# A change to a kernel

A Trainium2 kernel in raw Bass. Each change is traced through the code before it is run; then its result is given, and at the end why.

## The inputs

From the reference program:

~~~python
D_MODEL = 1024
BATCH = 1
SEQ = 256
DEPTH = 2
DEC_BATCH = 8
DEC_SEQ = 1
PAST_LEN = 2048
PAGE_SIZE = 128
N_HEADS = 16
HEAD_DIM = 64
WINDOWS = (128, 512, 2048)
DILATIONS = (1, 4, 16)
N_DGROUPS = 3
BAND = 128
N_BUCKETS = 32
MAX_DISTANCE = 2048
POOL_WINDOWS = (2, 4, 8, 16)
POOL_CH = D_MODEL // 4
POOL_STATE = max(POOL_WINDOWS) - 1
N_EGROUPS = 4
EXPERTS_PER_GROUP = 4
N_EXPERTS = N_EGROUPS * EXPERTS_PER_GROUP
TOP_K = 2
D_EXPERT = D_MODEL // 2
MOE_BLOCK = 1024
N_ATT = (DEPTH + 1) // 2
N_POOL = DEPTH // 2
RMS_EPS = 1e-6
NEG = -1e30
kernel_name = 'hybrid_dilated_pool_hmoe_step'
_drawn_inputs = setup_inputs
def setup_inputs(seed: int = 0) -> dict:
    key = jax.random.key(seed)
    ks = jax.random.split(key, 24)
    def nrm(k, shape, s=1.0):
        return s * jax.random.normal(k, shape, jnp.float32)
    def gain(k, shape):
        return 1.0 + 0.02 * jax.random.normal(k, shape, jnp.float32)
    qkv_cols = N_DGROUPS * 3 * N_HEADS * HEAD_DIM
    hd = N_HEADS * HEAD_DIM
    return {
        'x_prompt': nrm(ks[0], (BATCH, SEQ, D_MODEL)),
        'x_sample': nrm(ks[1], (DEC_BATCH, DEC_SEQ, D_MODEL)),
        'cache_kv_w128': nrm(ks[2], (N_ATT, DEC_BATCH, min(WINDOWS[0], PAST_LEN), 2, N_HEADS, HEAD_DIM)),
        'cache_kv_w512': nrm(ks[3], (N_ATT, DEC_BATCH, min(WINDOWS[1], PAST_LEN), 2, N_HEADS, HEAD_DIM)),
        'cache_kv_w2048': nrm(ks[4], (N_ATT, DEC_BATCH, min(WINDOWS[2], PAST_LEN), 2, N_HEADS, HEAD_DIM)),
        'state_pool': nrm(ks[5], (N_POOL, DEC_BATCH, POOL_STATE, D_MODEL)),
        'w_qkv': nrm(ks[6], (N_ATT, D_MODEL, qkv_cols), D_MODEL ** -0.5),
        'q_norm': gain(ks[7], (N_ATT, N_DGROUPS, HEAD_DIM)),
        'k_norm': gain(ks[8], (N_ATT, N_DGROUPS, HEAD_DIM)),
        'w_o': nrm(ks[9], (N_ATT, hd, D_MODEL), hd ** -0.5),
        'rel_bias': nrm(ks[10], (N_BUCKETS, N_DGROUPS * N_HEADS), 0.1),
        'attn_norm': gain(ks[11], (N_ATT, D_MODEL)),
        'pool_norm': gain(ks[12], (N_POOL, D_MODEL)),
        'pool_w': nrm(ks[13], (N_POOL, len(POOL_WINDOWS), POOL_CH, POOL_CH), POOL_CH ** -0.5),
        'pool_b': nrm(ks[14], (N_POOL, D_MODEL), 0.01),
        'pool_scale': gain(ks[15], (N_POOL, D_MODEL)),
        'ffn_norm': gain(ks[16], (DEPTH, D_MODEL)),
        'router_group_w': nrm(ks[17], (DEPTH, D_MODEL, N_EGROUPS), D_MODEL ** -0.5),
        'router_group_b': nrm(ks[18], (DEPTH, N_EGROUPS), 0.01),
        'router_expert_w': nrm(ks[19], (DEPTH, D_MODEL, N_EXPERTS), D_MODEL ** -0.5),
        'router_expert_b': nrm(ks[20], (DEPTH, N_EXPERTS), 0.01),
        'w_gate': nrm(ks[21], (DEPTH, N_EXPERTS, D_MODEL, D_EXPERT), D_MODEL ** -0.5),
        'w_up': nrm(ks[22], (DEPTH, N_EXPERTS, D_MODEL, D_EXPERT), D_MODEL ** -0.5),
        'w_down': nrm(ks[23], (DEPTH, N_EXPERTS, D_EXPERT, D_MODEL), D_EXPERT ** -0.5),
    }
def setup_inputs(seed=0):
    import zlib
    import numpy as np
    out = dict(_drawn_inputs(seed))
    spreads = {}
    factors = {'q_norm': 3.537,
     'k_norm': 3.595,
     'attn_norm': 2.818,
     'pool_b': 4.857,
     'pool_scale': 11.793,
     'router_expert_b': 19.989,
     'pool_norm': 2.909,
     'ffn_norm': 5.045,
     'router_group_b': 8.0}
    for name, (base, spread) in spreads.items():
        noise = np.random.default_rng([zlib.crc32(name.encode()), seed]).standard_normal(out[name].shape)
        drawn = base * np.exp(spread * noise) if base else spread * noise
        out[name] = __import__('jax').numpy.asarray(drawn.astype(out[name].dtype))
    for name, factor in factors.items():
        out[name] = (out[name] * factor).astype(out[name].dtype)
    return out
~~~

## The kernel

This version passes the check below. Parts that the changes do not touch are left out, as marked.

~~~python
from contextlib import ExitStack
import concourse.bass as bass
from concourse import mybir
ALU = mybir.AluOpType
ACT = mybir.ActivationFunctionType
F32 = mybir.dt.float32
I32 = mybir.dt.int32
AX_X = mybir.AxisListType.X
ds = bass.ds
P = 128
DILATIONS = (1, 4, 16)
WINDOWS = (128, 512, 2048)
POOL_WINDOWS = (2, 4, 8, 16)
NEG = -1e30
RMS_EPS = 1e-6
class Chain:
    def __init__(self, eng, sem):
        self.eng, self.sem, self.base, self.k, self.i, self.per = eng, sem, 0, 0, 0, 0
    def __call__(self, instruction):
        instruction.then_inc(self.sem, 1)
        self.k += 1
        self.eng.wait_ge(self.sem, self.i * self.per + (self.base + self.k))
    def enter(self, i, per, first=0):
        self.base += self.k - first * per
        self.k, self.i, self.per = 0, i, per
    def leave(self, end):
        assert self.k == self.per, (self.k, self.per)
        self.base += end * self.per
        self.k, self.i, self.per = 0, 0, 0
def build(nc, x_prompt, x_sample, cache_w128, cache_w512, cache_w2048, state_pool, w_qkv, q_norm,
# ... lines 31 to 34 left out
    _, SEQ, D = x_prompt.shape
    NS = x_sample.shape[0]
    T = SEQ + NS
    KT = D // P
    G = len(WINDOWS)
    NB, GH = rel_bias.shape
    H = GH // G
    HD = D // H
    PAIRS = H // 2
    BH = NS * H
    NE = w_gate.shape[1]
    FT = w_gate.shape[3] // P
    NG = router_group_w.shape[2]
    EPG = NE // NG
    NR = NG + NE
    LAYERS = w_gate.shape[0]
    STATE = state_pool.shape[2]
    BV = 3 * P
    CW = 512
    SLOT = KT * CW
    TPC = CW // P
    NZ = 3 * KT
    NQK = 2 * KT
    CHUNKS = G * NZ // TPC
    caches = (cache_w128, cache_w512, cache_w2048)
    kv_p, kv_s = (kv128_p, kv512_p, kv2048_p), (kv128_s, kv512_s, kv2048_s)
    HALF = NS // 2
    CAP = 64
    NP = NE // 2
    MAX_ROUNDS = LAYERS * NP * -(-T // CAP)
    assert SEQ == 2 * P and BH == P and KT * P == D and LAYERS == 2 and NZ // TPC == 6
    qkvs_dram = nc.dram_tensor("qkv_of_samples", [NS, 3, G, D], F32, kind="Internal").ap()
    bias_dram = nc.dram_tensor("bias_by_distance", [H, G, BV], F32, kind="Internal").ap()
    with ExitStack() as ctx:
        def sb(name, shape):
            return ctx.enter_context(nc.sbuf_tensor(name, shape, F32))
        def sem(name):
            return ctx.enter_context(nc.semaphore(name))
# ... lines 73 to 80 left out
        blockones = sb("blockones", [P, P])
        epsc = sb("epsc", [P, 1])
        NVEC = 6 * KT + 2 * G
        vec_rows = sb("vec_rows", [NVEC, P])
# ... lines 85 to 93 left out
        rstd = sb("rstd", [P, 2, T])
        small = sb("small", [P, 64])
        tri = sb("tri", [P, P])
        slot_no = sb("slot_no", [P, CAP])
        rounds_f = sb("rounds_f", [P, LAYERS, NP + 1])
        rounds_i = ctx.enter_context(nc.sbuf_tensor("rounds_i", [1, LAYERS * (NP + 1)], I32))
        same_head = sb("same_head", [BH, H])
        def slot(s):
            if s < 4:
                return ring_lo[:, s * SLOT:(s + 1) * SLOT]
            return region_a[:, (s - 4) * SLOT:(s - 3) * SLOT]
        qk = region_a[:, 0:G * 2 * KT * T].rearrange("p (g w k t) -> p g w k t", g=G, w=2, k=KT)
        v_tok = region_a[:, G * 2 * KT * T:].rearrange("p (b g c) -> p b g c", b=2, g=G)
        def cut(start, shape, region=scratch):
            n = 1
            for s in shape:
                n *= s
            assert start + n <= region.shape[1], (start, n)
            names = "abcd"[:len(shape)]
            v = region[:, start:start + n]
            if len(shape) > 1:
                v = v.rearrange(f"p ({' '.join(names)}) -> p {' '.join(names)}",
                                **{c: s for c, s in zip(names, shape)})
            return v
        x_tok = cut(0, (3, D))
        sq = cut(4352, (KT, T))
        bucket_p = cut(6528, (G, BV))
        bias_rows = cut(7680, (G, BV))
        zn = cut(0, (4, T))
        zsq = cut(4 * T, (2, T))
        zr = cut(6 * T, (2, T))
        zri = cut(8 * T, (2, T))
        k_tok = cut(8192, (D,)), cut(3072, (D,))
        s_keys = cut(10240, (G, BH))
        q_rep = cut(7168, (D,)), cut(9216, (D,))
        qkv_s = cut(4096, (3, D))
        v_new = cut(0, (G, D))
        o_own = cut(3072, (D,))
        s_rows = cut(4096, (G, P + 1))
        p_masked = cut(4608, (2, G, BH))
        qk_new = cut(9472, (2, G, HD))
        qk_prod = cut(5760, (G, HD))
        p_newm = cut(5952, (G, NS))
        p_newT = cut(5984, (G, BH))
        q_st = cut(6400, (2, G, SEQ))
        k_st = cut(7936, (2, G, SEQ))
        v_st = cut(0, (2, 2, G * P))
        probs = cut(1536, (2, 9 * P))
        probsT = cut(3840, (2, 9 * P))
        bias_t = ring_lo[:, 3 * SLOT:3 * SLOT + 4 * G * SEQ].rearrange("p (n g k) -> p n g k", n=4, g=G)
        u_tok = cut(0, (3, D))
        u_slots = cut(3072, (KT, P))
        silu = cut(4096, (FT * P,))
        hid = cut(4608, (FT, 2, CAP))
        y_pair = cut(5120, (D,))
        pick = cut(6144, (3, P))
        pick_gate = cut(6528, (3, P))
        place = cut(6912, (T,))
        logits = cut(7200, (3, NR))
        rt = cut(7264, (16, 3, NE))
        chosen = cut(8032, (3, NE))
# ... lines 155 to 161 left out
        PAD = POOL_WINDOWS[-1]
        A0 = 2 * SLOT
        pw = cut(A0, (KT, D // 4), region_a)
        inv_count = cut(A0 + 2048, (4, SEQ), region_a)
        state = cut(A0 + 3072, (D,), region_a)
        state_sum = cut(A0 + 4096, (4, NS), region_a)
        ext = cut(A0 + 4128, (2, 2, PAD + SEQ), region_a)
        pool_z = cut(A0 + 5216, (KT, T), region_a)
        pool_tok = cut(A0 + 7328, (D,), region_a)
        ybuf = cut(A0 + 8352, (2, T), region_a)
        zs_tmp = cut(A0 + 8880, (2, NS), region_a)
        bank = [ctx.enter_context(nc.psum_tensor(f"bank{n}", [P, 512], F32)) for n in range(8)]
        spread_bank = [bank[n] for n in (2, 3, 6, 7)]
        z_bank = [bank[n] for n in (0, 1, 6, 7)]
        x_landed, consts_landed, vecs_landed = sem("x_landed"), sem("consts_landed"), sem("vecs_landed")
        cache_copied = sem("cache_copied")
        ring_full = [sem(f"ring_full{n}") for n in range(6)]
        dve_own, pool_own = sem("dve_own"), sem("pool_own")
        setup_done, vecs_turned, bias_made = sem("setup_done"), sem("vecs_turned"), sem("bias_made")
        bias_copied, bias_stored = sem("bias_copied"), sem("bias_stored")
        x_turned, h_filled = sem("x_turned"), sem("h_filled")
        squares_ready, sums_ready = sem("squares_ready"), sem("sums_ready")
        root_ready, u_ready = sem("root_ready"), sem("u_ready")
        z_ready, zsq_ready, zsum_ready = sem("z_ready"), sem("zsq_ready"), sem("zsum_ready")
        zroot_ready, zn_ready, zn_kept = sem("zroot_ready"), sem("zn_ready"), sem("zn_kept")
        z_turned, z_stored, tokens_sent = sem("z_turned"), sem("z_stored"), sem("tokens_sent")
        q_rep_landed = [sem(f"q_rep_landed{n}") for n in range(2)]
        k_landed = [sem(f"k_landed{n}") for n in range(4)]
        q_sent, rows_sent, scored, o_own_ready, o_made = sem("q_sent"), sem("rows_sent"), sem("scored"), sem("o_own_ready"), sem("o_made")
        qk_new_landed, v_new_landed = sem("qk_new_landed"), sem("v_new_landed")
        s_turned = sem("s_turned")
        s_rows_ready, s_exp_ready, p_ready = sem("s_rows_ready"), sem("s_exp_ready"), sem("p_ready")
        p_turned, p_keys_ready = sem("p_turned"), sem("p_keys_ready")
        pv_s_ready, sample_done = sem("pv_s_ready"), sem("sample_done")
        qk_staged, v_staged = sem("qk_staged"), sem("v_staged")
        bias_landed = [sem(f"bias_landed{n}") for n in range(4)]
        scores_ready, biased, exps_ready = sem("scores_ready"), sem("biased"), sem("exps_ready")
        probs_ready, pt_ready = sem("probs_ready"), sem("pt_ready")
        pt_copied_dve, pt_copied_act = sem("pt_copied_dve"), sem("pt_copied_act")
        pv_ready, o_copied = sem("pv_ready"), sem("o_copied")
        wo_ready, wo_added = sem("wo_ready"), sem("wo_added")
        u_turned, u_tok_dve, u_tok_act = sem("u_turned"), sem("u_tok_dve"), sem("u_tok_act")
        rounds_ready, pick_ready, shifted = sem("rounds_ready"), sem("pick_ready"), sem("shifted")
        gathered, slots_dve, slots_act = sem("gathered"), sem("slots_dve"), sem("slots_act")
        place_made, place_ready, y_half, y_copied = sem("place_made"), sem("place_ready"), sem("y_half"), sem("y_copied")
        spread, spread_added, layer_added = sem("spread"), sem("spread_added"), sem("layer_added")
        logits_made, router_arg, router_exp = sem("logits_made"), sem("router_arg"), sem("router_exp")
        chosen_ready, positions_made = sem("chosen_ready"), sem("positions_made")
        up_ready = [sem("up_ready_even"), sem("up_ready_odd")]
        silu_ready, hid_rows_ready = sem("silu_ready"), sem("hid_rows_ready")
        hid_turned, hid_ready = sem("hid_turned"), sem("hid_ready")
# ... lines 213 to 218 left out
        ATTN_G, POOL_G, FFN_G, POOL_B, POOL_S = 0, KT, (2 * KT, 3 * KT), 4 * KT, 5 * KT
        QK_G = 6 * KT
        N_CONSTS = 11 + 2 * LAYERS
        SENT_PER_G = 4
        RING_KV = CHUNKS // 3
        RING_WO = RING_KV + 2
# ... lines 225 to 231 left out
        SLOTS = ((2, 3, 4), (5, 0, 1))
        FIRST_USES = (RING_WO + 1, RING_WO + 1, RING_WO, 0, 0, 0)
        def norm_sums(pe, n):
            pe.wait_ge(squares_ready, n + 1)
            for k in range(KT):
                last = nc.tensor.matmul(bank[7][:, 0:T], ones[:], sq[:, k, :], start=(k == 0), stop=(k == KT - 1))
            last.then_inc(sums_ready, 1)
        def norm_root(act_e, n, h_done, count):
            act_e.wait_ge(h_done, count)
            nc.scalar.activation(sq[:, :, :], hT[:], ACT.Square).then_inc(squares_ready, 1)
            act_e.wait_ge(sums_ready, n + 1)
            nc.scalar.activation(rstd[:, 0, :], bank[7][:, 0:T], ACT.Sqrt, bias=epsc[:, 0:1], scale=1.0 / D).then_inc(root_ready, 1)
        def norm_apply(dve, chain, n, gain):
            dve.wait_ge(root_ready, n + 1)
            chain(nc.vector.reciprocal(rstd[:, 1, :], rstd[:, 0, :]))
            for k in range(KT):
                last = nc.vector.scalar_tensor_tensor(out=uT[:, k, :], in0=hT[:, k, :], scalar=vecs[:, gain + k:gain + k + 1],
                                                      in1=rstd[:, 1, :], op0=ALU.mult, op1=ALU.mult)
            last.then_inc(u_ready, 1)
        def all_rounds(eng, layer, one_round, pair_start=None, chain=None):
            eng.wait_ge(rounds_ready, layer + 1)
            with eng.Fori(0, NP) as p:
                first, end = (eng.value_load(rounds_i[0:1, ds(p + (layer * (NP + 1) + n), 1)], min_val=n, max_val=MAX_ROUNDS)
                              for n in range(2))
                if pair_start is not None:
                    chain.enter(p, 2)
                    pair_start(layer, p)
                with eng.Fori(first, end) as q:
                    one_round(q, p)
            if chain is not None:
                chain.leave(NP)
        @block.sync
        def _(sp):
            sp.dma_start(x_tok[:, 0:2, :], x_prompt[0].rearrange("(b p) c -> p b c", p=P)).then_inc(x_landed, 16)
            sp.dma_start(x_tok[0:NS, 2, :], x_sample[:, 0, :]).then_inc(x_landed, 16)
            PIECES = (1, 4, 16)
            moved = []
            for src, out, n in zip(caches, kv_s, PIECES):
                m = (src.shape[2] - 1) * 2 * D
                moved.append([v[0].rearrange("b l w h e -> b (l w h e)")[:, at:at + m].rearrange("b (n x y) -> b n x y", n=n, x=16)
                              for v, at in ((out, 0), (src, 2 * D))])
            def move(g, b, n):
                views = []
                for v in moved[g]:
                    v = v[b] if isinstance(b, int) else v[ds(b, 1)].rearrange("a n x y -> (a n) x y")
                    views.append(v[n] if isinstance(n, int) else v[ds(n, 1)].rearrange("a x y -> (a x) y"))
                sp.dma_start(views[0], views[1]).then_inc(cache_copied, 16)
            N_PIECES = NS * sum(PIECES)
            IN_QKV = 9
# ... lines 281 to 283 left out
            for b in range(5):
                move(0, b, 0)
            sp.wait_ge(bias_stored, 16)
            for b in range(5, NS):
                move(0, b, 0)
            for n in range(PIECES[1]):
                move(1, 0, n)
            with sp.Fori(1, CHUNKS // 3) as r:
                for c in range(3):
                    sp.wait_ge(z_ready, r * (3 * TPC) + (c - 2) * TPC)
                    sp.dma_start(slot(c).rearrange("p (k n) -> p k n", k=KT),
                                 qkv_chunks[ds(r * 3 + c, 1)].rearrange("a p k n -> p (a k) n")).then_inc(ring_full[c], 16)
                    for n in range(3 * c, 3 * c + 3):
                        move(2, r, n)
            def bias_load(h, b):
                sp.dma_start(bias_t[:, b], bass.AP(tensor=bias_dram.tensor, offset=h * (G * BV),
                                                   ap=[[1, P], [BV, G], [1, SEQ]])).then_inc(bias_landed[b], 16)
# ... lines 301 to 320 left out
            def expert(e, odd, what):
                s = SLOTS[odd][what]
                src = expert_w[what]
                src = src[e] if isinstance(e, int) else src[ds(e, 1)].rearrange("a p k f -> p (a k) f")
                sp.dma_start(slot(s).rearrange("p (k f) -> p k f", k=FT if what == 2 else KT), src).then_inc(ring_full[s], 16)
            expert(0, 0, 0)
# ... lines 327 to 366 left out
            def rounds_at(layer, p):
                return sp.value_load(rounds_i[0:1, ds(p + layer * (NP + 1), 1)], min_val=1, max_val=MAX_ROUNDS)
            sp.wait_ge(rounds_ready, 1)
            with sp.Fori(1, NP + 1) as p:
                next_pair(p, rounds_at(0, p), [(2, 7, p - 1)])
            for b in range(1, 6):
                for n in range(IN_QKV, 16):
                    move(2, b, n)
            sp.wait_ge(rounds_ready, 2)
            with sp.Fori(1, NP) as p:
                next_pair(p + NP, rounds_at(1, p), [(2, 7, p + 7)])
            for n in range(PIECES[1]):
                move(1, 7, n)
            for n in range(13, 16):
                move(2, 0, n)
            move(2, 7, 15)
            for b in range(3):
                sp.wait_ge(y_ready, 2 * (b + 1))
                if b < 2:
                    sp.dma_start(y_prompt[0, b * P:(b + 1) * P, :], y_tok[:, b, :]).then_inc(y_sent, 16)
                else:
                    sp.dma_start(y_sample[:, 0, :], y_tok[0:NS, b, :]).then_inc(y_sent, 16)
            sp.wait_ge(y_sent, 48)
            sp.wait_ge(cache_copied, 16 * N_PIECES)
        @block.gpsimd
        def _(pool):
            pool.dma_start(pool_s[0, :, 0:STATE - 1, :].rearrange("b s c -> b (s c)"),
                           state_pool[0, :, 1:STATE, :].rearrange("b s c -> b (s c)")).then_inc(tokens_sent, 16)
            for g in range(G):
                def load_k(b):
                    pool.dma_start(slot(3)[:, b % 4 * D:(b % 4 + 1) * D], k_strided[g][b]).then_inc(k_landed[b % 4], 16)
                def load_q(b):
                    pool.dma_start(q_rep[b % 2][:, :], qkvs_dram[b, 0, ds(g, 1), :].to_broadcast([P, D])).then_inc(q_rep_landed[b % 2], 16)
                for b in range(4):
                    load_k(b)
                for n in range(NQK):
                    pool.wait_ge(zn_ready, g * NZ + n + 1)
                    nc.gpsimd.tensor_copy(qk[:, g, n // KT, n % KT, :], zn[:, n % 4, :]).then_inc(zn_kept, 1)
                    if n == KT + 3:
                        pool.wait_ge(z_stored, g * NZ + KT)
                        pool.dma_start(qkvs_dram[:, 0, g], qkv_s[0:NS, 0, :]).then_inc(q_sent, 16)
                    if n == KT + 5:
                        pool.wait_ge(q_sent, g * 16 + 16)
                        for b in range(2):
                            load_q(b)
                for b in range(NS):
                    pool.wait_ge(scored, g * NS + b + 1)
                    if b + 2 < NS:
                        load_q(b + 2)
                    if b + 4 < NS:
                        load_k(b + 4)
                pool.wait_ge(z_stored, (g + 1) * NZ)
                pool.dma_start(qkvs_dram[:, 1:3, g], qkv_s[0:NS, 1:3, :]).then_inc(rows_sent, 16)
                dst = kv_p[g][0, 0].rearrange("t w h e -> t w (h e)")
                if g == 0:
                    pool.dma_start(dst[:, 0, :], k_tok[1]).then_inc(tokens_sent, 16)
                    for a in range(2):
                        pool.dma_start(dst[a * HD:(a + 1) * HD, 1, :], v_tok[a * HD:(a + 1) * HD, 1, g, :]).then_inc(tokens_sent, 16)
                else:
                    for b in range(2):
                        pool.dma_start(dst[b * P:(b + 1) * P, 0, :], k_tok[b]).then_inc(tokens_sent, 16)
                    pool.dma_start(dst[:, 1, :].rearrange("(b p) c -> p b c", p=P), v_tok[:, :, g, :]).then_inc(tokens_sent, 16)
                pool.wait_ge(rows_sent, g * 16 + 16)
                pool.dma_start(kv_s[g][0, :, kv_s[g].shape[2] - 1].rearrange("b w h e -> b w (h e)"),
                               qkv_s[0:NS, 1:3, :]).then_inc(tokens_sent, 16)
            def stage_qk(pair, u):
                one = ds(pair, 1)
                for blk in range(2):
                    nc.gpsimd.tensor_copy(q_st[:, u, :, blk * P:(blk + 1) * P][:, :, ::-1],
                                          qk[:, :, 0, one, blk * P:(blk + 1) * P].rearrange("p g a t -> p (g a) t"))
                nc.gpsimd.tensor_copy(k_st[:, u], qk[:, :, 1, one, 0:SEQ].rearrange("p g a t -> p (g a) t")).then_inc(qk_staged, 1)
            def stage_v(pair, u):
                nc.gpsimd.tensor_copy(v_st[:, u].rearrange("p b (g c) -> p b g c", g=G),
                                      v_tok[:, :, :, ds(pair * P, P)]).then_inc(v_staged, 1)
            pool.wait_ge(tokens_sent, 16 * SENT_PER_G * G + 16)
            for pair in range(2):
                stage_qk(pair, pair)
            pool.wait_ge(sample_done, 1)
            for pair in range(2):
                stage_v(pair, pair)
            with pool.Fori(1, PAIRS // 2) as i:
                for u in range(2):
                    pool.wait_ge(scores_ready, i * 4 + (2 * u - 2))
                    stage_qk(i * 2 + u, u)
                    pool.wait_ge(pv_ready, i * 4 + (2 * u - 2))
                    stage_v(i * 2 + u, u)
            chain = Chain(pool, pool_own)
            def carry(place):
                return nc.gpsimd.tensor_tensor(small[:, place:place + 1], epsc[:, 0:1], epsc[:, 0:1], ALU.add)
            def pair_start(layer, p):
                e = p * 2
                chain(nc.gpsimd.tensor_copy(pair_at[:, 0], position[:, :, ds(e, 2)]))
                chain(nc.gpsimd.tensor_copy(pair_at[:, 1], gates[:, :, ds(e, 2)]))
                carry(56)
            def one_round(q, p):
                pool.wait_ge(place_made, q + 1)
                carry(57)
                for b in range(3):
                    n = P if b < 2 else NS
                    for e in range(2):
                        at = slice(e * CAP, (e + 1) * CAP)
                        nc.gpsimd.tensor_scalar(pick_gate[0:n, b, at], slot_no[0:n, :], pair_at[0:n, 0, b, e:e + 1],
                                                pair_at[0:n, 1, b, e:e + 1], ALU.is_equal, ALU.mult)
                        last = nc.gpsimd.tensor_scalar(pick[0:n, b, at], slot_no[0:n, :], pair_at[0:n, 0, b, e:e + 1], None, ALU.is_equal)
                last.then_inc(pick_ready, 1)
                pool.wait_ge(pick_ready, q + 1)
                carry(58)
                nc.gpsimd.tensor_scalar(pair_at[:, 0], pair_at[:, 0], -float(CAP), None, ALU.add).then_inc(shifted, 1)
                pool.wait_ge(shifted, q + 1)
                carry(59)
            carry(55).then_inc(place_made, 1)
            for layer in range(LAYERS):
                all_rounds(pool, layer, one_round, pair_start, chain)
        @block.scalar
        def _(ac):
# ... lines 482 to 490 left out
            dma(tri[:], c_tri).then_inc(consts_landed, 16)
            for at, v in ((ATTN_G, attn_norm[0]), (POOL_G, pool_norm[0]), (POOL_B, pool_b[0]), (POOL_S, pool_scale[0])):
                dma(vec_rows[at:at + KT, :], v.rearrange("(k p) -> k p", p=P)).then_inc(vecs_landed, 16)
            dma(vec_rows[FFN_G[0]:FFN_G[0] + 2 * KT, :], ffn_norm.rearrange("l (k p) -> (l k) p", p=P)).then_inc(vecs_landed, 16)
            for w, v in enumerate((q_norm, k_norm)):
# ... lines 496 to 505 left out
            ac.wait_ge(bias_copied, 1)
            dma(bias_dram.rearrange("h g d -> h g d"), bias_rows[0:H, :, :]).then_inc(bias_stored, 16)
            ac.wait_ge(bias_stored, 16)
            with ac.Fori(0, G) as g:
                for s in range(NZ + 4):
                    if s < NQK:
                        ac.wait_ge(z_ready, g * NZ + (s + 1))
                        nc.scalar.activation(zsq[:, s % 2, :], z_bank[s % 4][:, 0:T], ACT.Square).then_inc(zsq_ready, 1)
                    if 1 <= s <= NQK:
                        n = s - 1
                        ac.wait_ge(zsum_ready, g * NQK + (n + 1))
                        if n >= 2:
                            ac.wait_ge(zn_ready, g * NZ + (n - 1))
                        nc.scalar.activation(zr[:, n % 2, :], bank[2 + n % 2][:, 0:T], ACT.Sqrt, bias=epsc[:, 0:1],
                                             scale=1.0 / HD).then_inc(zroot_ready, 1)
                    if s >= 4:
                        n = s - 4
                        what, k = n // KT, n % KT
                        at = slice(k * P, (k + 1) * P)
                        src = bank[4 + n % 2]
                        if n == 0:
                            ac.wait_ge(tokens_sent, g * (16 * SENT_PER_G) + 16)
                        ac.wait_ge(z_turned, g * NZ + (n + 1))
                        if what == 1:
                            for b in range(2):
                                nc.scalar.activation(k_tok[b][:, at], src[:, b * P:(b + 1) * P], ACT.Copy)
                        if what == 2:
                            nc.scalar.activation(v_tok[:, :, ds(g, 1), at].rearrange("p b a c -> p (b a) c"),
                                                 src[:, 0:2 * P].rearrange("p (b c) -> p b c", b=2), ACT.Copy)
                        nc.scalar.activation(qkv_s[0:NS, what, at], src[0:NS, 2 * P:3 * P], ACT.Copy).then_inc(z_stored, 1)
            ac.wait_ge(rows_sent, 16 * G)
            ac.wait_ge(q_sent, 16 * G)
            ac.wait_ge(scored, G * NS)
            ac.wait_ge(zn_kept, G * NQK)
            ac.wait_ge(z_turned, G * NZ)
            for b in range(NS):
                dma(qk_new[b * H:(b + 1) * H].rearrange("p w g e -> p (w g) e"),
                    qkvs_dram[b, 0:2].rearrange("w g (h e) -> h (w g) e", e=HD)).then_inc(qk_new_landed, 16)
            dma(v_new[0:NS, :, :], qkvs_dram[:, 2, :, :]).then_inc(v_new_landed, 16)
            ac.wait_ge(s_rows_ready, 1)
            nc.scalar.activation(s_rows[:, :, :], s_rows[:, :, :], ACT.Exp, bias=small[:, 36:37],
                                 accum_out=small[:, 37:38]).then_inc(s_exp_ready, 1)
            def step(i, s, live, behind):
                h = i * 4 + s
                if live:
                    b = s % 2
                    ac.wait_ge(biased, h + 1)
                    nc.scalar.activation(probs[:, b, 0:G * P], probs[:, b, 0:G * P], ACT.Exp,
                                         bias=small[:, 8 * b + 3:8 * b + 4], accum_out=small[:, 8 * b + 5:8 * b + 6])
                    nc.scalar.activation(probs[:, b, G * P:], probs[:, b, G * P:], ACT.Exp,
                                         bias=small[:, 8 * b + 2:8 * b + 3], accum_out=small[:, 8 * b + 4:8 * b + 5]).then_inc(exps_ready, 1)
                if s % 2 == 0 and behind >= 4:
                    pair, u = i * 2 + (s // 2 - 2), s // 2 % 2
                    ac.wait_ge(pv_ready, h - 2)
                    for blk in range(2):
                        last = nc.scalar.activation(oT[:, ds(pair, 1), blk * P:(blk + 1) * P],
                                                    bank[6 + u][:, blk * P:(blk + 1) * P][:, ::-1].rearrange("p (a t) -> p a t", a=1), ACT.Copy)
                    last.then_inc(o_copied, 1)
# ... lines 564 to 578 left out
            for gi in range(4):
                dma(inv_count[:, gi, :], c_inv_count[gi:gi + 1, :].to_broadcast([P, SEQ])).then_inc(pool_landed, 16)
            dma(state[0:NS * STATE], state_pool[0].rearrange("b s c -> (b s) c")).then_inc(pool_landed, 16)
            dma(state_sum[0:NS * STATE], c_state_sum).then_inc(pool_landed, 16)
            for layer in range(LAYERS):
# ... lines 584 to 599 left out
                def one_round(q, p):
                    ac.wait_ge(gathered, q * 2 + 2)
                    nc.scalar.activation(u_slots[:, KT // 2:, :], bank[1].rearrange("p (k n) -> p k n", n=P), ACT.Copy).then_inc(slots_act, 1)
                    ac.wait_ge(place_made, q + 2)
                    nc.scalar.activation(place, bank[6][:, 0:T], ACT.Copy).then_inc(place_ready, 1)
                    for e in range(2):
                        rows = slice(e * CAP, (e + 1) * CAP)
                        ac.wait_ge(up_ready[e], q + 1)
                        nc.scalar.activation(silu[rows], bank[2][rows, :], ACT.Silu).then_inc(silu_ready, 1)
                    for a in range(2):
                        ac.wait_ge(y_half, q * 2 + (a + 1))
                        nc.scalar.activation(y_pair[:, a * 512:(a + 1) * 512], bank[4 + a][:, :], ACT.Copy).then_inc(y_copied, 1)
# ... lines 612 to 614 left out
        def _(dve):
            chain = Chain(dve, dve_own)
            vec = nc.vector
            vec.memset(ones[:], 1.0)
            vec.memset(epsc[:], RMS_EPS)
            vec.memset(small[:], 0.0)
            vec.memset(tab[NB:NB + 1, :], NEG)
            for a in range(2):
# ... lines 623 to 636 left out
                last = vec.tensor_copy(bias_rows[0:H, g, :], bank[4 + g][0:H, 0:BV])
            last.then_inc(bias_copied, 1)
            dve.wait_ge(consts_landed, 16 * N_CONSTS)
            for g in range(G):
                chain(vec.tensor_copy(tabrep[:, g, :, :], tab[0:NB, g * H:(g + 1) * H].rearrange("p (a h) -> p a h", a=1).to_broadcast([NB, NS, H])))
            norm_apply(dve, chain, 0, ATTN_G)
            with dve.Fori(0, G) as g:
                chain.enter(g, NQK + 1 + NS)
                chain(vec.tensor_copy(gains[:], vecs[:, ds(g * 2 + QK_G, 2)]))
                for n in range(NZ):
                    if n >= 4:
                        dve.wait_ge(z_turned, g * NZ + (n - 3))
                        if n - 4 < NQK:
                            dve.wait_ge(zn_kept, g * NQK + (n - 3))
                    if n < NQK:
                        dve.wait_ge(zroot_ready, g * NQK + (n + 1))
                        chain(vec.reciprocal(zri[:, n % 2, :], zr[:, n % 2, :]))
                        vec.scalar_tensor_tensor(out=zn[:, n % 4, :], in0=z_bank[n % 4][:, 0:T], scalar=gains[:, n // KT:n // KT + 1],
                                                 in1=zri[:, n % 2, :], op0=ALU.mult, op1=ALU.mult).then_inc(zn_ready, 1)
                    else:
                        dve.wait_ge(z_ready, g * NZ + (n + 1))
                        vec.tensor_copy(zn[:, n % 4, :], z_bank[n % 4][:, 0:T]).then_inc(zn_ready, 1)
                    b = n - (NZ - 2 - NS)
                    if 0 <= b < NS:
                        dve.wait_ge(q_rep_landed[b % 2], g * 64 + 16 * (b // 2 + 1))
                        dve.wait_ge(k_landed[b % 4], g * 32 + 16 * (b // 4 + 1))
                        k_tile = slot(3)[:, b % 4 * D:(b % 4 + 1) * D]
                        chain(vec.tensor_tensor(k_tile, k_tile, q_rep[b % 2][:, :], ALU.mult))
                        vec.tensor_reduce(out=s_keys[:, ds(g, 1), b * H:(b + 1) * H].rearrange("p a h -> p (a h)"),
                                          in_=k_tile.rearrange("p (h e) -> p h e", e=HD), axis=AX_X, op=ALU.add).then_inc(scored, 1)
                dve.wait_ge(z_turned, g * NZ + NZ)
                dve.wait_ge(zn_kept, g * NQK + NQK)
            chain.leave(G)
            dve.wait_ge(tokens_sent, 16 * SENT_PER_G * G + 16)
            vec.memset(p_masked, 0.0)
            dve.wait_ge(qk_new_landed, 16 * NS)
            chain(vec.tensor_tensor(qk_prod, qk_new[:, 0], qk_new[:, 1], ALU.mult))
            chain(vec.tensor_reduce(out=small[:, 32:32 + G], in_=qk_prod, axis=AX_X, op=ALU.add))
            dve.wait_ge(s_turned, 1)
            chain(vec.tensor_copy(s_rows, bank[0][:, 0:G * (P + 1)].rearrange("p (g k) -> p g k", g=G)))
            chain(vec.tensor_tensor(s_rows[:, :, P], s_rows[:, :, P], small[:, 32:32 + G], ALU.add))
            chain(vec.tensor_reduce(out=small[:, 35:36], in_=s_rows.rearrange("p g k -> p (g k)"), axis=AX_X, op=ALU.max))
            vec.tensor_scalar(small[:, 36:37], small[:, 35:36], -1.0, None, ALU.mult).then_inc(s_rows_ready, 1)
            dve.wait_ge(s_exp_ready, 1)
            chain(vec.reciprocal(small[:, 38:39], small[:, 37:38]))
            chain(vec.tensor_scalar(s_rows, s_rows, small[:, 38:39], None, ALU.mult))
            for g in range(G):
                last = vec.tensor_scalar(p_newm[:, g, :], same_batch[:], s_rows[:, g, P:P + 1], None, ALU.mult)
            last.then_inc(p_ready, 1)
# ... lines 686 to 691 left out
            for a in range(2):
                last = vec.tensor_tensor(o_own[:, a * 512:(a + 1) * 512].rearrange("p (h e) -> p h e", e=HD),
                                         bank[3 + a].rearrange("p (h e) -> p h e", e=HD),
                                         same_head[:, a * 8:(a + 1) * 8].rearrange("p (h x) -> p h x", x=1).to_broadcast([P, 8, HD]), ALU.mult)
            last.then_inc(o_own_ready, 1)
            dve.wait_ge(o_made, 1)
            vec.tensor_copy(oT[:, :, SEQ:], bank[5][:, 0:KT * NS].rearrange("p (k b) -> p k b", k=KT)).then_inc(sample_done, 1)
            def step(i, s, live, behind):
                h = i * 4 + s
                b = s % 2
                if live:
                    dve.wait_ge(scores_ready, h + 1)
                    dve.wait_ge(bias_landed[s], i * 16 + 16)
                    c = 8 * b
                    vec.memset(small[:, 60:61], 0.0)
                    vec.tensor_tensor_reduce(out=probs[:, b, 0:G * P].rearrange("p (g k) -> p g k", g=G), in0=bank[0][:, 0:G * P].rearrange("p (g k) -> p g k", g=G),
                                             in1=bias_t[:, s, :, P:], scale=1.0, scalar=NEG, op0=ALU.add, op1=ALU.max,
                                             accum_out=small[:, 16 + c:17 + c])
                    vec.tensor_tensor_reduce(out=probs[:, b, 3 * P:7 * P], in0=bank[1][:, :], in1=bias_t[:, s, 0:2, :].rearrange("p g k -> p (g k)"),
                                             scale=1.0, scalar=NEG, op0=ALU.add, op1=ALU.max, accum_out=small[:, 17 + c:18 + c])
                    chain(vec.tensor_tensor_reduce(out=probs[:, b, 7 * P:], in0=bank[2][:, 0:SEQ], in1=bias_t[:, s, 2, :],
                                                   scale=1.0, scalar=NEG, op0=ALU.add, op1=ALU.max, accum_out=small[:, 18 + c:19 + c]))
                    vec.tensor_scalar(small[:, c + 3:c + 4], small[:, 16 + c:17 + c], -1.0, None, ALU.mult)
                    vec.tensor_scalar(small[:, c + 2:c + 3], small[:, 17 + c:18 + c], small[:, 18 + c:19 + c], -1.0,
                                      ALU.max, ALU.mult).then_inc(biased, 1)
                if 1 <= behind <= H:
                    dve.wait_ge(pt_ready, h)
                    vec.tensor_copy(probsT[:, 1 - b, 0:4 * P], bank[3][:, :]).then_inc(pt_copied_dve, 1)
                if live:
                    dve.wait_ge(exps_ready, h + 1)
                    chain(vec.reciprocal(small[:, 8 * b + 6:8 * b + 8], small[:, 8 * b + 4:8 * b + 6]))
                    vec.tensor_scalar(probs[:, b, 0:G * P], probs[:, b, 0:G * P], small[:, 8 * b + 7:8 * b + 8], None, ALU.mult)
                    vec.tensor_scalar(probs[:, b, G * P:], probs[:, b, G * P:], small[:, 8 * b + 6:8 * b + 7], None,
                                      ALU.mult).then_inc(probs_ready, 1)
            for s in range(4):
# ... lines 727 to 733 left out
            for m in range(KT):
                dve.wait_ge(wo_ready, m + 1)
                vec.tensor_tensor(hT[:, m, :], bank[m % 2][:, 0:T], hT[:, m, :], ALU.add).then_inc(wo_added, 1)
            def wide(v, n):
                return v.to_broadcast([P, 3, n])
            def router(layer):
                lg, le = logits[:, :, 0:NG], logits[:, :, NG:]
# ... lines 741 to 753 left out
                rk = rank[:, :].rearrange("p (a n) -> p a n", a=1)
                chain(vec.tensor_tensor(r[2][:, :, 0:NG], r[2][:, :, 0:NG], rk[:, :, 0:NG].to_broadcast([P, 3, NG]), ALU.mult))
                chain(vec.tensor_reduce(out=r[3][:, :, 0:1], in_=r[2][:, :, 0:NG], axis=AX_X, op=ALU.max))
                chain(vec.tensor_tensor(r[2][:, :, 0:NG], r[2][:, :, 0:NG], wide(r[3][:, :, 0:1], NG), ALU.is_equal))
# ... lines 758 to 763 left out
                def first_of_largest(src, top, out):
                    chain(vec.tensor_reduce(out=top, in_=src, axis=AX_X, op=ALU.max))
                    chain(vec.tensor_tensor(out, src, wide(top, NE), ALU.is_equal))
                    chain(vec.tensor_tensor(out, out, rk.to_broadcast([P, 3, NE]), ALU.mult))
                    chain(vec.tensor_reduce(out=r[3][:, :, 0:1], in_=out, axis=AX_X, op=ALU.max))
                    chain(vec.tensor_tensor(out, out, wide(r[3][:, :, 0:1], NE), ALU.is_equal))
# ... lines 770 to 779 left out
                chain(vec.tensor_tensor(r[15][:, :, 0:1], r[14][:, :, 0:1], r[12][:, :, 0:1], ALU.mult))
                vec.tensor_tensor(chosen, r[7], r[10], ALU.add).then_inc(chosen_ready, 1)
                chain(vec.tensor_tensor(r[7], r[7], wide(r[14][:, :, 0:1], NE), ALU.mult))
                chain(vec.tensor_tensor(r[10], r[10], wide(r[15][:, :, 0:1], NE), ALU.mult))
# ... lines 784 to 798 left out
            def one_round(q, p):
                dve.wait_ge(gathered, q * 2 + 1)
                vec.tensor_copy(u_slots[:, 0:KT // 2, :], bank[0].rearrange("p (k n) -> p k n", n=P)).then_inc(slots_dve, 1)
                for e in range(2):
                    rows = slice(e * CAP, (e + 1) * CAP)
                    dve.wait_ge(silu_ready, q * 2 + (e + 1))
                    vec.tensor_tensor(hid_rows[rows], bank[3][rows, :], silu[rows], ALU.mult).then_inc(hid_rows_ready, 1)
                    dve.wait_ge(hid_turned, q * 2 + (e + 1))
                    vec.tensor_copy(hid[:, :, e, :], bank[0][:, e * FT * CAP:(e + 1) * FT * CAP].rearrange("p (f n) -> p f n", f=FT)).then_inc(hid_ready, 1)
                for m in range(KT):
                    dve.wait_ge(spread, q * KT + (m + 1))
                    vec.tensor_tensor(hT[:, m, :], spread_bank[m % 4][:, 0:T], hT[:, m, :], ALU.add).then_inc(spread_added, 1)
            def experts(layer):
                dve.wait_ge(rounds_ready, layer + 1)
                all_rounds(dve, layer, one_round)
                vec.memset(small[:, 62:63], 0.0).then_inc(layer_added, 1)
            norm_apply(dve, chain, 1, FFN_G[0])
            router(0)
# ... lines 817 to 841 left out
            for m in range(KT):
                dve.wait_ge(pool_y_ready, m + 1)
                chain(vec.tensor_scalar(ybuf[:, m % 2, :], bank[1 + m % 2][:, 0:T], vecs[:, POOL_B + m:POOL_B + m + 1],
                                        vecs[:, POOL_S + m:POOL_S + m + 1], ALU.add, ALU.mult))
                vec.tensor_tensor(hT[:, m, :], hT[:, m, :], ybuf[:, m % 2, :], ALU.add).then_inc(pool_y_added, 1)
            norm_apply(dve, chain, 3, FFN_G[1])
            router(1)
# ... lines 849 to 855 left out
        def _(pe):
# ... lines 857 to 874 left out
            with pe.Fori(0, G) as g:
                for s in range(NZ + 3):
# ... lines 877 to 887 left out
                    if 1 <= s <= NQK:
                        n = s - 1
                        pe.wait_ge(zsq_ready, g * NQK + (n + 1))
                        if n >= 2:
                            pe.wait_ge(zroot_ready, g * NQK + (n - 1))
                        mm(bank[2 + n % 2][:, 0:T], blockones[:], zsq[:, n % 2, :], start=True, stop=True).then_inc(zsum_ready, 1)
                    if s >= 3:
# ... lines 895 to 1020 left out
            def one_round(q, p, layer):
                def weights_there(s):
                    pe.wait_ge(ring_full[s], p * 16 + 16 * (layer * NP + FIRST_USES[s] + 1))
# ... lines 1024 to 1037 left out
                def turn_hidden(e):
                    rows = slice(e * CAP, (e + 1) * CAP)
                    pe.wait_ge(hid_rows_ready, q * 2 + (e + 1))
                    for f in range(FT):
                        at = (e * FT + f) * CAP
                        if f == 0:
                            mm(bank[0][:, at:at + CAP], hid_rows[rows, f * P:(f + 1) * P], ident[rows, rows], start=True, stop=True)
                        else:
                            last = nc.tensor.transpose(bank[0][:, at:at + CAP], hid_rows[rows, f * P:(f + 1) * P], ident[rows, rows])
                    last.then_inc(hid_turned, 1)
                def down(e, a):
                    weights_there(SLOTS[e][2])
                    pe.wait_ge(hid_ready, q * 2 + (e + 1))
                    for f in range(FT):
                        last = mm(bank[4 + a][e * CAP:(e + 1) * CAP, :], hid[:, f, e, :], weights[e][2][:, f, a * 512:(a + 1) * 512],
                                  start=(f == 0), stop=(f == FT - 1))
                    return last
# ... lines 1055 to 1069 left out
                for m in range(KT):
                    if m % 4 == 0:
                        pe.wait_ge(y_copied, q * 2 + (m // 4 + 1))
                    if m >= 4:
                        pe.wait_ge(spread_added, q * KT + (m - 3))
                    mm(spread_bank[m % 4][:, 0:T], y_pair[:, m * P:(m + 1) * P], place, start=True, stop=True).then_inc(spread, 1)
            def experts(layer):
                all_rounds(pe, layer, lambda q, p: one_round(q, p, layer))
# ... lines 1078 to 1108 left out
def constants():
# ... lines 1110 to 1113 left out
    def bucket(dist):
        df = np.maximum(dist, exact).astype(np.float32)
        large = exact + (np.log(df / np.float32(exact)) / np.float32(math.log(max_distance / exact))
                         * np.float32(n_buckets - exact)).astype(np.int32)
        return np.where(dist < exact, dist, np.minimum(large, n_buckets - 1))
    one = np.float32(1)
# ... lines 1120 to 1128 left out
    same = np.repeat(np.eye(ns, dtype=np.float32), P // ns, axis=0)
    rank = np.tile(np.concatenate([16 - np.arange(16), np.arange(64)]).astype(np.float32), (P, 1))
    rank = np.concatenate([rank, np.tile(np.eye(16, dtype=np.float32), (ns, 1))], 1)
# ... lines 1132 to 1140 left out
_INS = ['x_prompt', 'x_sample', 'cache_kv_w128', 'cache_kv_w512', 'cache_kv_w2048', 'state_pool', 'w_qkv', 'q_norm',
        'k_norm', 'w_o', 'rel_bias', 'attn_norm', 'pool_norm', 'pool_w', 'pool_b', 'pool_scale', 'ffn_norm',
        'router_group_w', 'router_group_b', 'router_expert_w', 'router_expert_b', 'w_gate', 'w_up', 'w_down']
_OUTS = [(1, 256, 1024), (8, 1, 1024), (1, 1, 128, 2, 16, 64), (1, 1, 256, 2, 16, 64), (1, 1, 256, 2, 16, 64),
         (1, 1, 15, 1024), (1, 8, 128, 2, 16, 64), (1, 8, 512, 2, 16, 64), (1, 8, 2048, 2, 16, 64), (1, 8, 15, 1024)]
def kernel(**inputs):
# ... lines 1147 to 1153 left out
    for name, a in given:
        arrays[f"in_{name}_dram"] = a
        args.append(nc.dram_tensor(f"in_{name}_dram", a.shape, _mybir.dt.from_np(a.dtype), kind="ExternalInput").ap())
    for i, shape in enumerate(_OUTS):
        args.append(nc.dram_tensor(f"out_{i}_dram", shape, _mybir.dt.float32, kind="ExternalOutput").ap())
# ... lines 1159 to 1162 left out
~~~

## The check

Each version is built for the chip and then run in the instruction-level simulator with its race detector on. The run must end, and the outputs must be finite and agree with the reference within bounds. A version can fail by a data race, a semaphore race, a deadlock, NaN or inf, wrong values, a read of memory that it has not written, or a refusal by the build. The simulator fills memory that was never written with NaN and refuses most reads of bytes that still belong to an earlier tile.

## Change 1, to the kernel above

~~~diff
--- before.py
+++ after.py
@@ -127,6 +127,7 @@
         s_keys = cut(10240, (G, BH))
         q_rep = cut(7168, (D,)), cut(9216, (D,))
         qkv_s = cut(4096, (3, D))
+        q_row = cut(4096, (3, D))
         v_new = cut(0, (G, D))
         o_own = cut(3072, (D,))
         s_rows = cut(4096, (G, P + 1))
@@ -185,7 +186,7 @@
         z_ready, zsq_ready, zsum_ready = sem("z_ready"), sem("zsq_ready"), sem("zsum_ready")
         zroot_ready, zn_ready, zn_kept = sem("zroot_ready"), sem("zn_ready"), sem("zn_kept")
         z_turned, z_stored, tokens_sent = sem("z_turned"), sem("z_stored"), sem("tokens_sent")
-        q_rep_landed = [sem(f"q_rep_landed{n}") for n in range(2)]
+        q_rows_landed, q_spread = sem("q_rows_landed"), sem("q_spread")
         k_landed = [sem(f"k_landed{n}") for n in range(4)]
         q_sent, rows_sent, scored, o_own_ready, o_made = sem("q_sent"), sem("rows_sent"), sem("scored"), sem("o_own_ready"), sem("o_made")
         qk_new_landed, v_new_landed = sem("qk_new_landed"), sem("v_new_landed")
@@ -395,24 +396,36 @@
             for g in range(G):
                 def load_k(b):
                     pool.dma_start(slot(3)[:, b % 4 * D:(b % 4 + 1) * D], k_strided[g][b]).then_inc(k_landed[b % 4], 16)
-                def load_q(b):
-                    pool.dma_start(q_rep[b % 2][:, :], qkvs_dram[b, 0, ds(g, 1), :].to_broadcast([P, D])).then_inc(q_rep_landed[b % 2], 16)
+                def spread_q(b):
+                    at = 32 * (b // 3 + 1)
+                    if b % 2 == 0 and b <= 2:
+                        pool.wait_ge(zn_kept, g * NQK + (NQK - 2 + b))
+                    if b >= 1:
+                        pool.wait_ge(q_spread, g * NS + b)
+                    pool.wait_ge(bias_stored, 16)
+                    nc.gpsimd.partition_broadcast(q_rep[b % 2][:, :], q_row[at:at + 1, b % 3, :], channels=P).then_inc(q_spread, 1)
                 for b in range(4):
                     load_k(b)
                 for n in range(NQK):
                     pool.wait_ge(zn_ready, g * NZ + n + 1)
+                    if n == KT + 6:
+                        pool.wait_ge(q_spread, g * NS + 2)
                     nc.gpsimd.tensor_copy(qk[:, g, n // KT, n % KT, :], zn[:, n % 4, :]).then_inc(zn_kept, 1)
                     if n == KT + 3:
                         pool.wait_ge(z_stored, g * NZ + KT)
+                        for at in range(0, NS, 3):
+                            n_rows = min(3, NS - at)
+                            pool.dma_start(q_row[32 * (at // 3 + 1):32 * (at // 3 + 1) + 1, 0:n_rows, :],
+                                           qkv_s[at:at + n_rows, 0, :]).then_inc(q_rows_landed, 16)
                         pool.dma_start(qkvs_dram[:, 0, g], qkv_s[0:NS, 0, :]).then_inc(q_sent, 16)
                     if n == KT + 5:
-                        pool.wait_ge(q_sent, g * 16 + 16)
+                        pool.wait_ge(q_rows_landed, g * 48 + 48)
                         for b in range(2):
-                            load_q(b)
+                            spread_q(b)
                 for b in range(NS):
                     pool.wait_ge(scored, g * NS + b + 1)
                     if b + 2 < NS:
-                        load_q(b + 2)
+                        spread_q(b + 2)
                     if b + 4 < NS:
                         load_k(b + 4)
                 pool.wait_ge(z_stored, (g + 1) * NZ)
@@ -658,7 +671,7 @@
                         vec.tensor_copy(zn[:, n % 4, :], z_bank[n % 4][:, 0:T]).then_inc(zn_ready, 1)
                     b = n - (NZ - 2 - NS)
                     if 0 <= b < NS:
-                        dve.wait_ge(q_rep_landed[b % 2], g * 64 + 16 * (b // 2 + 1))
+                        dve.wait_ge(q_spread, g * NS + b + 1)
                         dve.wait_ge(k_landed[b % 4], g * 32 + 16 * (b // 4 + 1))
                         k_tile = slot(3)[:, b % 4 * D:(b % 4 + 1) * D]
                         chain(vec.tensor_tensor(k_tile, k_tile, q_rep[b % 2][:, :], ALU.mult))
~~~

### Trace

1. The diff, hunk by hunk.
   - `q_row = cut(4096, (3, D))`: a new name over scratch columns 4096..7167, the same columns as `qkv_s`.
   - `q_rep_landed` (two semaphores) goes; `q_rows_landed` and `q_spread` come.
   - Pool: `load_q` (DMA broadcast from `qkvs_dram`) becomes `spread_q` (`partition_broadcast` from `q_row` into `q_rep[b % 2]`). At n == KT+3, three DMAs copy `qkv_s` rows into `q_row`. At n == KT+5, the wait on `q_sent` becomes a wait on `q_rows_landed`. A wait at n == KT+6 is added.
   - DVE: the wait on `q_rep_landed` becomes `q_spread >= g*NS + b + 1`.

2. Do `q_row` and `qkv_s` clash? ACT writes `qkv_s[0:NS, ...]`, partitions 0..7. The DMA destinations start at `32 * (at // 3 + 1)`: at = 0, 3, 6 give partitions 32, 64, 96, one partition each. The rows are disjoint.

3. Earlier users of the same columns: `sq` holds 4352..6463, `bucket_p` 6528..7679, `bias_rows` 7680..8831. The q_row DMAs wait `z_stored >= g*24 + 8`. ACT makes those increments after its own `bias_stored` wait, and z follows the norm that read `sq`. `q_rep[0]` is 7168..8191 and touches `bias_rows`; `pool.wait_ge(bias_stored, 16)` covers that DMA's read. `bucket_p`'s readers lie in left-out lines, but `bias_rows` is derived before `bias_copied`, which precedes `bias_stored`.

4. Indices. The DMAs place sample rows 0..2 on partition 32, 3..5 on 64, 6..7 on 96 (n_rows = 2). `spread_q(b)` reads partition `32*(b//3+1)`, index `b % 3`: b=0 gives (32,0), b=2 (32,2), b=3 (64,0), b=5 (64,2), b=7 (96,1). All are written; the unfilled (96,2) is never read. `q_rows_landed` gets 48 per g and is waited at `g*48+48`, a full count, so partial completions of one DMA cannot stand in for another.

5. Operand legality. The source `qkv_s[at:at+n_rows, 0, :]` is [3,1024] and the destination `[1,3,1024]`: equal element counts, different rank. The destination steps partitions only in dim 0 (size 1), and the later dims run inside the row, as the Trainium skill requires of SBUF DMA patterns. Whether the builder wants equal shapes is not printed. `partition_broadcast` runs on GpSimd, SBUF to SBUF; the Trainium skill does not say which source partition it accepts. This remains a modest refusal risk.

6. Pool order around the broadcasts. GpSimd instructions in sequence are not a barrier between Q7 cores. `q_row` comes from DMA and is covered by a semaphore. For b=0, `zn_kept >= g*16+14` is met exactly after copies n = 0..13. For b=1, `q_spread >= g*8+1`. At n = 14, `q_spread >= g*8+2` holds the next copy. For b=2, `zn_kept >= g*16+16` and `q_spread >= g*8+2`. The last, b=7, waits g*8+7. Each count equals the increments issued so far, with no alternative source.

7. Reuse of `q_rep`. `spread_q(2)` overwrites `q_rep[0]` after `scored >= g*8+1`. DVE increments `scored` on the reduce, after `chain` has waited for the multiply that read `q_rep[0]`. For b=7, `q_rep[1]` waits for `scored >= g*8+6`, which covers b=5. DVE's wait g*8+b+1 matches broadcast b. Between groups Pool waits `scored` for all eight, and DVE waited for `q_spread` g*8+8 first, so the next group's DMAs into `q_row` follow the last broadcast's read. Closed.

8. Deadlock? DVE at n = 14 issues zn 14, then waits `q_spread` g*8+1. Pool reaches that broadcast after zn 13 and after `z_stored` g*24+8, which needs no score. DVE at n = 16 needs `q_spread` g*8+3; Pool needs `scored` g*8+1 and copies 14 and 15, fed by zn 14 and zn 15, issued before. No cycle among the printed lines.

9. The removed wait. Before, Pool ran `pool.wait_ge(q_sent, g * 16 + 16)` before `load_q`. It ordered the DRAM read of `qkvs_dram`, now gone. Did it also order something else? The DMA `pool.dma_start(qkvs_dram[:, 0, g], qkv_s[0:NS, 0, :]).then_inc(q_sent, 16)` is still issued and reads `qkv_s` partitions 0..7, columns 4096..5119.

10. The next writer of those bytes is ACT in group g+1: `nc.scalar.activation(qkv_s[0:NS, what, at], ...)` with what = 0. Its only guard against the token DMAs is `ac.wait_ge(tokens_sent, g * (16 * SENT_PER_G) + 16)` at n == 0: 80 for g = 1, 144 for g = 2. Those counts come from the state DMA plus four DMAs per group, none of them the q DMA. In the old code Pool issued the token DMAs after its `q_sent` wait, so `tokens_sent` carried that completion to ACT. Now Pool passes only `q_rows_landed`, which covers the three row DMAs, not the q DMA.

11. Does another wait carry it? `rows_sent >= g*16+16` covers `qkvs_dram[:, 1:3, g]`, a different DMA. `scored` and `q_spread` derive from `q_rows_landed`; `zn_kept` comes from copies fed by `zn_ready`. The printed `q_sent` wait left is ACT's `ac.wait_ge(q_sent, 16 * G)`, after the whole loop. It protects the later reads of `qkvs_dram` but comes after ACT has overwritten `qkv_s` for g = 1 and g = 2. PE's loop body is partly left out; a wait there is not visible.

12. Could sharing the Pool queue order it? The Trainium skill says that DMAs through one queue are not ordered for a kernel author and that the completion semaphore is the ordering available. It does say a later completed descriptor implies an earlier one on that engine has finished reading, but one DMA need not use the same engines as another. The kernel also waits `rows_sent` before the final `kv_s` DMA, whose output does not depend on it; that wait serves precisely to carry the read's end to ACT through `tokens_sent`. The q DMA has lost its counterpart. In time the read ends long before group g+1, so values would stay right; the ordering is what is missing.

13. Semaphore side: the three `q_sent` increments are now mutually unwaited, but the sole printed wait is for the full 48, which all three must supply. No semaphore race follows.

14. Weighing. Indices, broadcast order and reuse of `q_rep` close. The first fault is a write after read on `qkv_s[0:8, 0, :]`: the q DMA of g = 0 reads it, ACT's first stores of g = 1 write it, and no printed wait joins them. It holds on every schedule for a detector that orders by semaphores. Smaller risks are a refusal of `partition_broadcast` or of the unequal DMA shapes, and a detector that takes one queue's DMAs as ordered. The forecast is a data race.

Verdict before the run: it fails with a data race (chance of passing: 27 in 100).

### Result

The version passed the check.

## Why change 1 passed

A near version failed with a data race:

~~~text
RaceCondition: Serialization hazard (Pool instruction with Q7 core 2 reading SBUF partitions 32-47 then Pool instruction with Q7 core 0 reading SBUF partitions 32-47): the earlier instruction is Pool instruction #29 and engine Pool is only synchronized with Pool instructions through #19 when the current instruction issues; two Q7 cores both reading, or both writing, the same 16 SBUF partitions at the same time can corrupt data and hang the Pool engine (seen on trn2 hardware). Make the Pool engine wait for the earlier instruction's completion before it issues the current one.
Earlier instruction:
[cut]
~~~

From that version to this one:

~~~diff
--- before.py
+++ after.py
@@ -392,6 +392,4 @@
         @block.gpsimd
         def _(pool):
-            def carry(place):
-                return nc.gpsimd.tensor_tensor(small[:, place:place + 1], epsc[:, 0:1], epsc[:, 0:1], ALU.add)
             pool.dma_start(pool_s[0, :, 0:STATE - 1, :].rearrange("b s c -> b (s c)"),
                            state_pool[0, :, 1:STATE, :].rearrange("b s c -> b (s c)")).then_inc(tokens_sent, 16)
@@ -401,5 +399,9 @@
                 def spread_q(b):
                     at = 32 * (b // 3 + 1)
-                    carry(40 + b)
+                    if b % 2 == 0 and b <= 2:
+                        pool.wait_ge(zn_kept, g * NQK + (NQK - 2 + b))
+                    if b >= 1:
+                        pool.wait_ge(q_spread, g * NS + b)
+                    pool.wait_ge(bias_stored, 16)
                     nc.gpsimd.partition_broadcast(q_rep[b % 2][:, :], q_row[at:at + 1, b % 3, :], channels=P).then_inc(q_spread, 1)
                 for b in range(4):
@@ -407,4 +409,6 @@
                 for n in range(NQK):
                     pool.wait_ge(zn_ready, g * NZ + n + 1)
+                    if n == KT + 6:
+                        pool.wait_ge(q_spread, g * NS + 2)
                     nc.gpsimd.tensor_copy(qk[:, g, n // KT, n % KT, :], zn[:, n % 4, :]).then_inc(zn_kept, 1)
                     if n == KT + 3:
@@ -461,4 +465,6 @@
                     stage_v(i * 2 + u, u)
             chain = Chain(pool, pool_own)
+            def carry(place):
+                return nc.gpsimd.tensor_tensor(small[:, place:place + 1], epsc[:, 0:1], epsc[:, 0:1], ALU.add)
             def pair_start(layer, p):
                 e = p * 2
~~~

The easiest break is the turn from full-width Pool copies to a broadcast. In a Pool compute instruction the Q7 cores count from the operand's start partition. A copy starting at partition 0 has core 2 read partitions 32-47; `q_row[at:at + 1, b % 3, :]` with at = 32 has core 0 read there. The message gives the rule: the Pool engine must wait for the earlier instruction first.

The near version put only `carry(40 + b)` there. That waits for nothing, and itself reads `epsc[:, 0:1]` from partition 0. The cut message hides the earlier instruction; it is likely that carry or a tensor copy.

Here `zn_kept` waits for 14 copies before b = 0 and 16 before b = 2, `q_spread` waits for each preceding broadcast, and `pool.wait_ge(q_spread, g * NS + 2)` covers the reverse turn, before copy 14. After b = 7, `scored` closes the group.

The forecast's `qkv_s` overwrite is held by `tokens_sent` at 80 and 144, each every token increment issued so far. By the Trainium skill's DMA page, all 16 engines post for each SWDGE DMA, and a later completion on one engine's queue means earlier reads there are finished. That the simulator orders it this way is likely; left-out PE lines might order it too.

On a chip. No chip run of this version is shown, and a pass in the simulator leaves that open.

The trace in hindsight. Step 12 went wrong: "one DMA need not use the same engines as another". That holds for the data, but Pool DMAs are SWDGE, and the DMA page has all 16 engines post the increment whatever the shape. The token DMAs follow the q DMA on Pool's queue, and ACT waits for their whole total, so each engine has finished the q DMA's reads. The suspected hazard was a write after a read. Steps 12 and 14 therefore called a fault that the passing version does not have, and "on every schedule" had no support; the counts of step 10 are right. Step 12's claim that the `rows_sent` wait "serves precisely to carry the read's end to ACT" had no support either, since the `kv_s` DMA behind it is on the same queue.

Step 6 recounted the right waits and said that Pool instructions in sequence are no barrier between Q7 cores. It never asked which core reads which partitions, although `at = 32 * (b // 3 + 1)` beside copies from partition 0 raises that question. Step 5's doubts about the broadcast operand and the unequal DMA shapes were not borne out by the build.

To carry over. When a Pool instruction starting at another partition is put among full-width ones, check for completion waits at both turns. When a DMA's own wait is dropped, ask whether a full wait on a later DMA of the same SWDGE queue still proves its reads finished.
